# A change to a kernel

A Trainium2 kernel in raw Bass. Each change is traced through the code before it is run; then its result is given, and at the end why.

## The inputs

From the reference program:

~~~python
D_MODEL = 2048
BATCH = 1
SEQ = 256
DEPTH = 1
CHUNK = 64
N_MIXERS = 2
EPS = 1e-6
GLA_HEADS = 4
GLA_KEY_WIDTH = D_MODEL // 2
GLA_VAL_WIDTH = D_MODEL
GLA_DK = GLA_KEY_WIDTH // GLA_HEADS
GLA_DV = GLA_VAL_WIDTH // GLA_HEADS
GLA_GATE_RANK = 16
GLA_GATE_TEMP = 16.0
GLA_IN_WIDTH = 2 * GLA_KEY_WIDTH + 2 * GLA_VAL_WIDTH + GLA_GATE_RANK
S5_WIDTH = D_MODEL // 2
S5_GROUP = 16
S5_GROUPS = S5_WIDTH // S5_GROUP
S5_STATE = 64
S5_DT_MIN = 1e-3
S5_DT_MAX = 1e-1
S5_EIG_CLIP = -1e-4
MLP_HIDDEN = 4 * D_MODEL
N_HEADS = 8
HEAD_DIM = 128
ATTN_W = N_HEADS * HEAD_DIM
MOBA_BLOCK = 256
MOBA_TOPK = 3
MOBA_QCHUNK = 64
N_BUCKETS = 32
MAX_DISTANCE = 128
LRU_W = D_MODEL // 2
LRU_BLOCKS = 8
LRU_BW = LRU_W // LRU_BLOCKS
LRU_CONV = 4
LRU_C = 8.0
SC_W = D_MODEL // 2
SC_CONV = 3
D_FF = 4 * D_MODEL
N_BRANCH = 3
IN_SPLITS = (ATTN_W, ATTN_W, ATTN_W, LRU_W, LRU_W, SC_W, SC_W, SC_W, N_BRANCH * D_MODEL)
N_IN = sum(IN_SPLITS)
_drawn_inputs = setup_inputs
def setup_inputs(seed=0):
    out = dict(first_inputs(seed))
    for name, value in second_inputs(seed + 1).items():
        if name != "x":
            out[name + "_2"] = value
    return out
def setup_inputs(seed=0):
    import zlib
    import numpy as np
    out = dict(_drawn_inputs(seed))
    spreads = {}
    factors = {'gla_o_norm': 5.062,
     'mlp_norm': 2.989,
     'norm_mix_g_2': 2.793,
     'gate_b_2': 8.0,
     'rel_table_2': 6.578,
     'lru_ba_2': 64.0,
     'lru_bx_2': 28.693,
     'norm_mlp_g_2': 11.793,
     'final_g_2': 7.798,
     'lru_conv_b_2': 7.747}
    for name, (base, spread) in spreads.items():
        noise = np.random.default_rng([zlib.crc32(name.encode()), seed]).standard_normal(out[name].shape)
        drawn = base * np.exp(spread * noise) if base else spread * noise
        out[name] = __import__('jax').numpy.asarray(drawn.astype(out[name].dtype))
    for name, factor in factors.items():
        out[name] = (out[name] * factor).astype(out[name].dtype)
    return out
~~~

## The kernel

This version passes the check below. Parts that the changes do not touch are left out, as marked.

~~~python
from contextlib import ExitStack, contextmanager
import numpy as np
import concourse.bass as bass
from concourse import mybir
F32 = mybir.dt.float32
F32R = mybir.dt.float32r
ALU = mybir.AluOpType
ACT = mybir.ActivationFunctionType
AX_X = mybir.AxisListType.X
P = 128
T = 256
TT = T // P
D = 2048
KT = D // P
NB = 256
UK = 4
SLOTS = 4
SPACE = 200
PAIRS = KT // 2
EPS = 1e-6
HEADS, DK, DV, CHUNK = 4, 256, 512, 64
NCH = T // CHUNK
KEYW, VALW, RANK, TEMP = 1024, 2048, 16, 16.0
HID = 4 * D
NCK = HID // D
AH, AD = 8, 128
NBUCKET, MAXDIST = 32, 128
LW, CONV, SCONV = 1024, 4, 3
LKT = LW // P
NEG = -1e30
BW = 3 * P
STREAM = [("gk", 4, 4), ("gv", 8, 4), ("gq", 4, 4), ("gr", 8, 4), ("go", 8, 4), ("m1", 64, 4),
# ... lines 33 to 40 left out
ROUNDS = _u // SLOTS
MIX_UNITS = (4, 2, 4, 2, 4, 2)
# ... lines 43 to 46 left out
ROWS = {}
# ... lines 48 to 53 left out
ROWS_A = _r
# ... lines 55 to 59 left out
ROWS_B = _r - P
CHUNK_PAIRS = [(0, 1), (0, 2), (0, 3), (1, 2), (1, 3), (2, 3)]
class Steps:
    def __init__(self, eng, sem):
        self.eng, self.sem, self.n, self.count = eng, sem, 0, 0
    def done(self, ins):
        ins.then_inc(self.sem, 1)
        self.n, self.count = self.n + 1, self.count + 1
        self.eng.wait_ge(self.sem, self.n)
    @contextmanager
    def loop(self, lo, hi, per):
        start, count = self.n, self.count
        with self.eng.Fori(lo, hi) as i:
            self.n = start + (i - lo) * per
            yield i
            assert self.count - count == per, (self.count - count, per)
        self.n, self.count = start + (hi - lo) * per, count + (hi - lo) * per
def bucket_rows():
    dist = (T - 1) - np.arange(BW)
    n = np.maximum(dist, 0)
    exact = NBUCKET // 2
    nf = np.maximum(n, 1).astype(np.float32)
    large = exact + (np.log(nf / np.float32(exact)) / np.float32(np.log(MAXDIST / exact))
                     * np.float32(NBUCKET - exact)).astype(np.int32)
    b = np.where(n < exact, n, np.minimum(large, NBUCKET - 1))
    b = np.where(dist < 0, NBUCKET, b)
    return (np.arange(NBUCKET + 1)[:, None] == b[None, :]).astype(np.float32)
def build(nc, a, out, scratch):
    ctx = ExitStack()
    top = [4352]
    def at(name, shape, dt=F32, offset=None):
        size = -(-int(np.prod(shape[1:])) * 4 // 32) * 32
        if offset is None:
            offset = top[0]
            top[0] += size
        return nc.alloc_sbuf_tensor_at(name, shape, dt, offset=offset)
    KB = 1024
    raw = at("raw", [P, SLOTS, UK, NB])
    HIGHS, LOWS = 16, SLOTS * UK * NB + 52
    wsp = at("wsp", [P, 2 * SLOTS * UK * NB + P], F32R)
    def w_part(k, slot):
        n = UK * NB
        start = HIGHS + k * LOWS + slot * n
        return wsp[:, start:start + n].rearrange("p (t n) -> p t n", t=UK)
    def both_parts(slot, t):
        row = (slot * UK + t) * NB
        return wsp[:, HIGHS:HIGHS + 2 * LOWS].rearrange("p (k n) -> p k n", k=2)[:, :, row:row + NB]
    xs = at("xs", [P, KT, 2, T], F32R)
    arena_h = top[0]
    hs = at("hs", [P, KT, 2, T], F32R)
    xres = at("xres", [P, KT, T])
    arena_z = top[0]
    mixs = at("mixs", [P, KT, 2, T], F32R)
# ... lines 113 to 146 left out
    xpad = at("xpad", [P, 2, T + CONV - 1])
    sq = at("sq", [P, 2, 2, T])
    ssq = at("ssq", [P, 2, 2, T])
    rstd = at("rstd", [P, T])
    rres = at("rres", [P, T])
    rtmp = at("rtmp", [P, T])
    rcol = at("rcol", [P, TT])
    xsum = at("xsum", [P, TT])
    xsquare = at("xsquare", [P, D], offset=arena_m)
    par = at("par", [P, 2 * P])
    stage = at("stage", [P, 2, P], offset=arena_g + 13 * KB)
    ident = at("ident", [P, P])
    ones = at("ones", [P, P])
    cst = at("cst", [P, 2])
    gmix = at("gmix", [P, KT])
    c8 = at("c8", [P, LKT])
    lam_t = at("lam_t", [P, 3, LKT])
    segm = at("segm", [P, LKT, T], offset=arena_g)
    dec = at("dec", [P, 6, LKT])
    btot = at("btot", [P, NCH, LKT])
    glow = at("glow", [P, T], F32R, offset=arena_g + 12 * KB)
    wgu = at("wgu", [P, KEYW], F32R, offset=arena_g + 8 * KB)
    wgu_raw = at("wgu_raw", [P, KEYW], offset=arena_g + 16 * KB)
    onehot = at("onehot", [NBUCKET + 1, BW], offset=arena_h + 30 * KB)
    table = at("table", [NBUCKET + 1, AH])
    amax = at("amax", [P, 2])
    asum = at("asum", [P, 2])
    ainv = at("ainv", [P, 2])
    assert top[0] <= 229344, top[0]
    def psum(name, shape):
        return ctx.enter_context(nc.psum_tensor(name, shape, F32))
    acc = psum("acc", [P, 2, 2, 2, T])
    flat = [psum(f"misc{i}", [P, 2 * T]) for i in range(4)]
    M = [m[:].rearrange("p (a b) -> p a b", a=2) for m in flat]
    def sem(name):
        return ctx.enter_context(nc.semaphore(name))
    raw_landed = [sem(f"raw_landed{i}") for i in range(SLOTS)]
    hi_done, lo_done, unit_used = sem("hi_done"), sem("lo_done"), sem("unit_used")
    corr_ready, main_read = sem("corr_ready"), sem("main_read")
    value_ready, hi_ready, split_done = sem("value_ready"), sem("hi_ready"), sem("split_done")
    f_in, f_out = sem("f_in"), sem("f_out")
    sq_ready, ssq_done, norm_mm = sem("sq_ready"), sem("ssq_done"), sem("norm_mm")
    std_done, rstd_done, ssq_clear = sem("std_done"), sem("rstd_done"), sem("ssq_clear")
    x_landed = [sem(f"x_landed{q}") for q in range(4)]
    par_landed, wg_landed, tab_landed = sem("par_landed"), sem("wg_landed"), sem("tab_landed")
    const_done, zero_done = sem("const_done"), sem("zero_done")
    gain_landed, par_mm, par_done, x_mm = sem("gain_landed"), sem("par_mm"), sem("par_done"), sem("x_mm")
    bias_mm, bias_copied, bias_out, skew_landed = (sem("bias_mm"), sem("bias_copied"),
                                                   sem("bias_out"), sem("skew_landed"))
    bias_free = sem("bias_free")
    wg_hi, wg_ready, glow_mm, glow_corr, glow_done = (sem("wg_hi"), sem("wg_ready"), sem("glow_mm"),
                                                      sem("glow_corr"), sem("glow_done"))
    wgu_clear, wgu_hi, wgu_ready = sem("wgu_clear"), sem("wgu_hi"), sem("wgu_ready")
    gate_mm, gate_abs, gate_min, gate_ln = (sem("gate_mm"), sem("gate_abs"), sem("gate_min"),
                                            sem("gate_ln"))
    rcol_mm = sem("rcol_mm")
    x_kept, diag_ready = sem("x_kept"), sem("diag_ready")
    suffix_done, suffix_exp, dec_diff, dec_done = (sem("suffix_done"), sem("suffix_exp"),
                                                   sem("dec_diff"), sem("dec_done"))
    kd_ready, sc_mm, sc_copied, o_mm, o_copied = (sem("kd_ready"), sem("sc_mm"), sem("sc_copied"),
                                                  sem("o_mm"), sem("o_copied"))
    osum_done, onorm_mm, ostd_done = sem("osum_done"), sem("onorm_mm"), sem("ostd_done")
    qk_mm, attn_max, attn_exp, attn_ready = (sem("qk_mm"), sem("attn_max"), sem("attn_exp"),
                                             sem("attn_ready"))
    at_mm, at_copied, pv_mm, ya_hi, ya_done = (sem("at_mm"), sem("at_copied"), sem("pv_mm"),
                                               sem("ya_hi"), sem("ya_done"))
    qkv_ready, xc_ready, wax_landed = sem("qkv_ready"), sem("xc_ready"), sem("wax_landed")
    ga_mm, gx_mm, ga_act, gx_act = sem("ga_mm"), sem("gx_mm"), sem("ga_act"), sem("gx_act")
    lru_v, lru_s, lru_done, lam_in, lam_out = (sem("lru_v"), sem("lru_s"), sem("lru_done"),
                                               sem("lam_in"), sem("lam_out"))
    y_mm, y_copied, y_scaled, out_done = sem("y_mm"), sem("y_copied"), sem("y_scaled"), sem("out_done")
    act_steps, dve_steps, pool_steps = sem("act_steps"), sem("dve_steps"), sem("pool_steps")
    def prm(name, j=0, n=1):
        r = ROWS[name][0] + j
        return par[:, bass.ds(r, n)] if not isinstance(r, int) else par[:, r:r + n]
    def bc(ap, n=2):
        return ap[:].unsqueeze(1).to_broadcast([P, n, T])
    def kt_of(t, k):
        return t[:, k] if isinstance(k, int) else t[:, bass.ds(k, 1)].squeeze(1)
    def pair(t, i):
        return t[:, bass.ds(2 * i, 2)] if not isinstance(i, int) else t[:, 2 * i:2 * i + 2]
    LAST = BLOCK0["m2"] + 63
    def mlp_walk(loop, name, up, down):
        b0, r0 = BLOCK0[name], ROUND0[name]
        def go(fn, c, p, **kw):
            half = 0 if fn is up else 8
            for g in range(2):
                i = 2 * p + g
                fn(c, i, b0 + 16 * c + half + i, r0 + 16 * c + half + i, g, **kw)
        go(up, 0, 0, first=True)
        with loop(1, 4, "up") as p:
            go(up, 0, p)
        with loop(0, 4, "down") as p:
            go(down, 0, p)
        with loop(1, NCK - 1, "chunk") as c:
            with loop(0, 4, "up") as p:
                go(up, c, p)
            with loop(0, 4, "down") as p:
                go(down, c, p)
        with loop(0, 4, "up") as p:
            go(up, NCK - 1, p)
        go(down, NCK - 1, 0, last=True)
        with loop(1, 3, "last") as p:
            go(down, NCK - 1, p, last=True)
        go(down, NCK - 1, 3, last=True)
    def straight_walk(names, fn):
        for name in names:
            n = next(k for s, k, _ in STREAM if s == name)
            for i in range(n):
                fn(name, i, BLOCK0[name] + i, ROUND0[name] + i, i % 2)
    def mix_walk(loop, fn):
        b0, r0 = BLOCK0["mix"], ROUND0["mix"]
        with loop(1, 5, "mix") as m:
            u = 0
            for s in range(2):
                for j, units in enumerate(MIX_UNITS):
                    g = (6 * s + j) % 2
                    fn(j, 2 * m + (s - 2), b0 + 12 * m + (6 * s + j - 12), r0 - 9 + 9 * m, u, units, g)
                    u += units
    def units_of(round_, first, n):
        return [(round_ + (first + k) // SLOTS, (first + k) % SLOTS) for k in range(n)]
    GLA_A = ["gk", "gv", "gq", "gr"]
# ... lines 269 to 276 left out
    def _(sp):
        def load(w, row, col, rnd, slot, free=False):
            src = w[bass.ds(row, UK * P), bass.ds(col, NB)].rearrange("(t p) n -> p t n", p=P)
            if not free and not (isinstance(rnd, int) and rnd == 0):
                sp.wait_ge(lo_done, SLOTS * (rnd - 1) + slot + 1)
            sp.dma_start(raw[:, slot], src).then_inc(raw_landed[slot], 16)
        def loop(lo, hi, _):
            return sp.Fori(lo, hi)
        def block_load(w, col, rnd):
            for u in range(4):
                load(w, UK * P * u, col, rnd, u)
        def parameters(names):
            for name in names:
                r, k = ROWS[name]
                sp.dma_start(stage[r % P:r % P + k, r // P], a[name].rearrange("(r p) -> r p", p=P)).then_inc(par_landed, 16)
# ... lines 292 to 304 left out
        def straight(name, i, b, rnd, g):
            if name == "gk" and i < 2:
                return
            w, col = w_cols[name]
            block_load(a[w], col + i * NB, rnd)
        straight_walk(GLA_A + ["go"], straight)
        def up(c, i, b, rnd, g, first=False):
            block_load(w_up[0], c * D + i * NB, rnd)
        def down(c, i, b, rnd, g, last=False):
            for u in range(4):
                load(w_up[1], c * D + UK * P * u, i * NB, rnd, u)
# ... lines 316 to 322 left out
        def straight2(name, i, b, rnd, g):
            w, col = w_cols[name]
            block_load(a[w], col + i * NB, rnd)
            if (name, i) == ("k", 0):
                sp.wait_ge(unit_used, SLOTS * ROUND0["q"])
                for k, g in enumerate(("lru_wa_2", "lru_wx_2")):
                    sp.dma_start(wax[:, k], a[g].rearrange("g p n -> p g n")).then_inc(wax_landed, 16)
        straight_walk(L2_A, straight2)
        def mix(j, n, b, rnd, first, units, g):
            slots = units_of(rnd, first, units)
            if j % 2 == 0:
                for k, (r, s) in enumerate(slots):
                    load(a["w_in_2"], UK * P * k, 8192 + (j // 2) * D + n * NB, r, s)
            else:
                w = a[("w_attn_o_2", "w_lru_o_2", "w_sc_o_2")[j // 2]]
                load(w, UK * P, n * NB, *slots[1])
                load(w, 0, n * NB, *slots[0], free=True)
# ... lines 340 to 350 left out
    def _(pool):
        own = Steps(pool, pool_steps)
        own.done(pool.memset(ident[:], 0.0))
        pool.affine_select(out=ident[:], in_=ident[:], compare_op=ALU.not_equal, fill=1.0, base=0,
                           pattern=[[-1, P]], channel_multiplier=1).then_inc(const_done, 1)
        pool.memset(ones[:], 1.0).then_inc(const_done, 1)
        pool.memset(cst[:, 0:1], EPS).then_inc(const_done, 1)
        pool.memset(cst[:, 1:2], 1.0).then_inc(const_done, 1)
        for norm in range(5):
            two = norm == 2
            if norm:
                pool.wait_ge(norm_mm, norm)
                own.done(pool.memset(ssq[:], 0.0))
                with pool.Fori(0, PAIRS) as i:
                    pool.wait_ge(sq_ready, 8 * (norm - 1) + i + 1)
                    if norm > 1:
                        pool.wait_ge(ssq_done, 8 * (norm - 1) + i)
                    else:
                        pool.wait_ge(ssq_done, i)
                    for k in range(1 + two):
# ... lines 371 to 386 left out
    def _(pe):
        def loop(lo, hi, _):
            return pe.Fori(lo, hi)
        BROKEN = {"gk": (1, 2, 3), "gv": (0, 1), "gq": (0, 2, 3), "gr": (0, 1, 2, 3), "k": (1,), "v": (0,), "xr": range(4),
                  "scc": range(4), "scx": range(4), "br": (0,)}
        def spacer(to):
            pe.matmul(to[:, 0:SPACE], xs[:, 0, 0, 0:P], xs[:, 0, 0, 0:SPACE], start=True, stop=True, skip_group_check=True)
        def gemm(b, units, g, x, ready, k0=0, tokens_out=False, mid=None, before=None, mid_unit=2, spaced=False):
            if not (isinstance(b, int) and b < 2):
                pe.wait_ge(main_read, b - 1)
            for u, (rnd, slot) in enumerate(units):
                if before:
                    before(u)
                pe.wait_ge(lo_done, SLOTS * rnd + slot + 1)
                for s, v in ready(u):
                    pe.wait_ge(s, v)
                for t in range(UK):
                    k = UK * u + t
                    start, stop = k == 0, (u == len(units) - 1 and t == UK - 1)
                    for j in range(2):
                        cols = slice(j * P, j * P + P)
                        if tokens_out:
                            pe.matmul(acc[:, g, j], x[:, k0 + k, 0, cols], both_parts(slot, t), start=start,
                                      stop=False, skip_group_check=True)
                            ins = pe.matmul(acc[:, g, j, 1], x[:, k0 + k, 1, cols], w_part(0, slot)[:, t],
                                            start=False, stop=stop, skip_group_check=True)
                        else:
                            pe.matmul(acc[:, g, j], w_part(0, slot)[:, t, cols], x[:, k0 + k], start=start,
                                      stop=False, skip_group_check=True)
                            ins = pe.matmul(acc[:, g, j, 1], w_part(1, slot)[:, t, cols], x[:, k0 + k, 0],
                                            start=False, stop=stop, skip_group_check=True)
                        if t == j == 0:
                            if spaced and u == 0:
                                spacer(acc[:, g, 1, 0])
                            if mid and u == mid_unit + 1:
                                spacer(flat[1])
                ins.then_inc(unit_used, 1)
                if mid and u == mid_unit:
                    mid()
        def norm(n, two=False):
            def run():
                pe.wait_ge(ssq_done, 8 * n)
                for s, v in {1: [(ostd_done, HEADS)], 2: [(std_done, 2)], 3: [(gx_act, 4)]}[n]:
                    pe.wait_ge(s, v)
                for k in range(1 + two):
                    for j in range(2):
                        ins = pe.matmul(M[0][:, k], ones[:], ssq[:, k, j], start=(j == 0), stop=(j == 1),
                                        skip_group_check=True)
                ins.then_inc(norm_mm, 1)
            return run
        def split_upto(base):
            return lambda u: [(split_done, base + 2 * (u + 1))]
        pe.wait_ge(const_done, 2)
        pe.wait_ge(gain_landed, 16)
        pe.transpose(M[3][:, 0, 0:KT], stage[0:KT, 0], ident[0:KT, 0:KT]).then_inc(par_mm, 1)
        def inputs(u):
            for i in ((0, 1, 2, 3, 4, 5), (6, 7), (), ())[u]:
                if i % 2 == 0:
                    pe.wait_ge(x_landed[i // 2], 16)
                if i == 3:
                    pe.wait_ge(par_done, 1)
                if i >= 4:
                    pe.wait_ge(split_done, i - 3)
                    if i % 2 == 0:
                        pe.wait_ge(x_kept, i // 2 - 1)
                for t in range(2):
                    for j in range(TT):
                        k = 2 * i + t
                        ins = pe.transpose(M[i % 4][:, t, j * P:(j + 1) * P], xtok[:, j, k * P:(k + 1) * P], ident[:])
                ins.then_inc(x_mm, 1)
        def first_norm():
            pe.wait_ge(diag_ready, 1)
            pe.wait_ge(x_kept, 4)
            pe.wait_ge(const_done, 2)
            for j in range(TT):
                ins = pe.matmul(M[0][:, 0, j * P:(j + 1) * P], ones[:], h[:, 0, j * P:(j + 1) * P], start=True, stop=True,
                                skip_group_check=True)
            ins.then_inc(norm_mm, 1)
            pe.wait_ge(par_landed, 16 * (len(ROWS) - 1))
            pe.wait_ge(split_done, PAIRS)
            pe.transpose(M[3][:, 0, 0:ROWS_A], stage[0:ROWS_A, 0], ident[0:ROWS_A, 0:ROWS_A])
            pe.transpose(M[3][:, 1, 0:ROWS_B], stage[0:ROWS_B, 1], ident[0:ROWS_B, 0:ROWS_B]).then_inc(par_mm, 1)
        def hooks(name, i):
            if (name, i) == ("gv", 0):
                pe.wait_ge(zero_done, 3)
                pe.wait_ge(tab_landed, 32)
                pe.wait_ge(gate_min, 2)
                pe.wait_ge(gate_abs, 2)
                pe.matmul(flat[3][0:AH, 0:BW], table[:], onehot[:], start=True, stop=True).then_inc(bias_mm, 1)
            if (name, i) == ("gk", 1):
                pe.wait_ge(wg_ready, 1)
                for k in range(KT):
                    ins = pe.matmul(M[1], wgs[:, k].rearrange("p a b -> p (a b)"), xs[:, k], start=(k == 0),
                                    stop=(k == KT - 1), skip_group_check=True)
                ins.then_inc(glow_mm, 1)
            if name == "gk" and i in (2, 3):
                pe.wait_ge(glow_done, 1)
                pe.wait_ge(wgu_ready, 1)
                pe.wait_ge(par_done, 2)
                if i == 3:
                    pe.wait_ge(gate_min, 1)
                    pe.wait_ge(gate_abs, 1)
                for f in range(4):
                    ft = 4 * (i - 2) + f
                    ins = pe.matmul(M[2 + f // 2][:, f % 2], wgu[:, ft * P:(ft + 1) * P], glow[:],
                                    start=True, stop=True, skip_group_check=True)
                ins.then_inc(gate_mm, 1)
            step = {"gq": i, "gr": 4 + i}.get(name, 99)
            if 1 <= step <= 4:
                hd = step - 1
                pe.wait_ge(kd_ready, hd + 1)
                if hd:
                    pe.wait_ge(sc_copied, hd)
                for cs in range(NCH):
                    rows = slice((cs % 2) * CHUNK, (cs % 2) * CHUNK + CHUNK)
                    for ct in range(cs, NCH):
                        for dt in range(2):
                            if ct == cs:
                                keys = kT[:, 2 * hd + dt, cs * CHUNK:(cs + 1) * CHUNK]
                            else:
                                keys = keys_dec[:, hd % 2, dt, CHUNK_PAIRS.index((cs, ct))]
                            ins = pe.matmul(M[1][rows, cs // 2, ct * CHUNK:(ct + 1) * CHUNK], keys,
                                            qT[:, 2 * hd + dt, ct * CHUNK:(ct + 1) * CHUNK],
                                            start=(dt == 0), stop=(dt == 1), skip_group_check=True)
                ins.then_inc(sc_mm, 1)
            if 2 <= step <= 5:
                hd = step - 2
                pe.wait_ge(sc_copied, hd + 1)
                pe.wait_ge(bias_copied, 1)
                if hd:
# ... lines 517 to 535 left out
        def straight(name, i, b, rnd, g):
            mid = first_norm if (name, i) == ("gk", 1) else None
            before = inputs if (name, i) == ("gk", 0) else None
            gemm(b, units_of(rnd, 0, 4), g, xs, split_upto(PAIR0["x1"]), tokens_out=(name == "gv"), mid=mid,
                 before=before, mid_unit=3, spaced=i in BROKEN.get(name, ()))
            hooks(name, i)
        straight_walk(GLA_A, straight)
        def out_proj(name, x, base):
            r0, b0 = ROUND0[name], BLOCK0[name]
            with pe.Fori(0, 4) as p:
                for g in range(2):
                    gemm(b0 + 2 * p + g, units_of(r0 + 2 * p + g, 0, 4), g, x, split_upto(base))
        out_proj("go", hs, PAIR0["gr"])
        def mlp(name, x_base, h_base, norm_no, final):
            def up(c, i, b, rnd, g, first=False):
                gemm(b, units_of(rnd, 0, 4), g, xs, split_upto(x_base),
                     mid=norm(norm_no) if first and g == 0 else None)
            def down(c, i, b, rnd, g, last=False):
                gemm(b, units_of(rnd, 0, 4), g, hs, split_upto(h_base + 8 * c), spaced=last and final and not (isinstance(i, int) and i < 2))
                if last and final:
                    y_transpose(i)
            mlp_walk(loop, name, up, down)
        def y_transpose(i):
            if isinstance(i, int) and i == 0:
                return
            pe.wait_ge(value_ready, FINAL0 - PAIRS + i)
            if not (isinstance(i, int) and i == 1):
                pe.wait_ge(y_copied, i - 1)
            for t in range(2):
                for j in range(TT):
                    ins = pe.transpose(M[1][:, j, t * P:(t + 1) * P], h[:, t, j * P:(j + 1) * P], ident[:])
            ins.then_inc(y_mm, 1)
        mlp("m1", PAIR0["xm1"], PAIR0["h1"], 1, False)
        def hooks2(name, i):
# ... lines 570 to 601 left out
            if 4 <= s < 12:
# ... lines 603 to 609 left out
                for j in range(2):
                    ins = pe.matmul(M[0][:, j], wax[:, kind, 2 * li + j], xc[:, 2 * li + j], start=True, stop=True,
                                    skip_group_check=True)
                ins.then_inc(gx_mm if kind else ga_mm, 1)
        def straight2(name, i, b, rnd, g):
            mid = norm(2, two=True) if (name, i) == ("q", 0) else None
            gemm(b, units_of(rnd, 0, 4), g, xs, split_upto(PAIR0["x2"]), tokens_out=(name == "v"), mid=mid,
                 spaced=i in BROKEN.get(name, ()))
            hooks2(name, i)
        straight_walk(L2_A, straight2)
        def mix(j, n, b, rnd, first, units, g):
            if j % 2 == 0:
                gemm(b, units_of(rnd, first, units), g, xs, lambda u: [])
            else:
                x, k0 = ((hs, 0), (hs, LKT), (ycs, 0))[j // 2]
                gemm(b, units_of(rnd, first, units), g, x,
                     lambda u: [(split_done, PAIR0["mix"])] + ([(ya_done, AH)] if j == 1 else []), k0=k0)
        mix_walk(loop, mix)
        out_proj("lo", mixs, PAIR0["mix"])
# ... lines 629 to 631 left out
        for j in range(TT):
            for k in range(2):
                ins = pe.matmul(M[0][:, 0, 2 * j:2 * j + 2], ssq[:, 0, k, j * P:(j + 1) * P], ones[:, 0:2], start=(k == 0),
                                stop=(k == 1), skip_group_check=True)
        ins.then_inc(norm_mm, 1)
    def look_ahead(rnd, first, n):
        return units_of(rnd + 1, first, n)
    def is_past_end(rnd):
        return isinstance(rnd, int) and rnd >= ROUNDS
    @block.scalar
    def _(act):
        own = Steps(act, act_steps)
        PER = {"up": 0, "down": 0, "chunk": 0, "last": 0, "mix": 0}
        def loop(lo, hi, kind):
            return own.loop(lo, hi, PER[kind])
        def split_hi(rnd, slot):
            if is_past_end(rnd):
                return
            act.wait_ge(raw_landed[slot], 16 * (rnd + 1))
            if not (isinstance(rnd, int) and rnd == 0):
                act.wait_ge(unit_used, SLOTS * (rnd - 1) + slot + 1)
            act.activation(w_part(0, slot), raw[:, slot], ACT.Copy).then_inc(hi_done, 1)
        def evac(b, rnd, first, n, g):
            ahead = look_ahead(rnd, first, n)
            for r, s in ahead[:-1]:
                split_hi(r, s)
            r, s = units_of(rnd, first, n)[-1]
            act.wait_ge(unit_used, SLOTS * r + s + 1)
            act.activation(corr[:, g], acc[:, g, :, 1], ACT.Copy).then_inc(corr_ready, 1)
            split_hi(*ahead[-1])
        def emit(pair_no, dst, i, src=h):
            act.wait_ge(value_ready, pair_no + 1 - PAIRS)
            act.activation(pair(dst, i)[:, :, 0], src[:], ACT.Copy).then_inc(hi_ready, 1)
        def squares(n, i, gain=None):
            if not (n == 1 and isinstance(i, int) and i == 0):
                act.wait_ge(ssq_done, 8 * (n - 1) + i)
            ins = act.activation(sq[:, 0], pair(xres, i), ACT.Square)
            if gain:
                for j in range(2):
                    ins = act.activation(sq[:, 1, j], kt_of(xres, 2 * i + j), ACT.Square, scale=prm(gain, 2 * i + j))
            ins.then_inc(sq_ready, 1)
        def function(no, func, biases=None):
            act.wait_ge(f_in, no + 1)
            if biases is None:
                act.activation(fo[:], z[:], func).then_inc(f_out, 1)
            else:
                for j in range(2):
                    ins = act.activation(fo[:, j], z[:, j], func, bias=biases[j])
                ins.then_inc(f_out, 1)
        def std(n):
            act.wait_ge(norm_mm, n + 1)
            act.activation(rtmp[:], M[0][:, 0], ACT.Sqrt, scale=1.0 / D, bias=cst[:, 0:1]).then_inc(std_done, 1)
            if n == 2:
                act.wait_ge(rstd_done, 3)
                act.activation(rtmp[:], rstd[:], ACT.Sqrt, scale=1.0 / D, bias=cst[:, 0:1]).then_inc(std_done, 1)
        act.dma_start(stage[0:KT, 0], a["gla_norm"].rearrange("(r p) -> r p", p=P)).then_inc(gain_landed, 16)
        act.wait_ge(par_done, 1)
        for i in range(PAIRS):
            act.wait_ge(x_mm, i + 1)
            for j in range(2):
                ins = act.activation(xs[:, 2 * i + j, 0], M[i % 4][:, j], ACT.Copy, scale=prm("gla_norm", 2 * i + j))
            if i % 2 == 1:
                ins = act.activation(xres[:, 2 * i:2 * i + 2], M[i % 4], ACT.Copy)
            ins.then_inc(hi_ready, 1)
            if i % 2 == 1:
                split_hi(0, i // 2)
        act.wait_ge(const_done, 4)
        def first_evac(g):
            def token_squares(j):
                for q in range(4):
                    act.wait_ge(x_landed[q], 16)
                own.done(act.activation(xsquare[:], xtok[:, j], ACT.Square, accum_out=xsum[:, j:j + 1]))
            split_hi(1, 0)
            split_hi(1, 1)
            token_squares(0)
            split_hi(1, 2)
            token_squares(1)
            split_hi(1, 3)
            act.activation(rcol[:], xsum[:], ACT.Sqrt, scale=1.0 / D, bias=cst[:, 0:1]).then_inc(std_done, 1)
            act.wait_ge(unit_used, SLOTS)
            act.activation(corr[:, g], acc[:, g, :, 1], ACT.Copy).then_inc(corr_ready, 1)
        def gla_hooks(name, i):
            if (name, i) == ("gv", 0):
                act.wait_ge(bias_mm, 1)
                act.activation(bias_rows[:], flat[3][0:AH, 0:BW], ACT.Copy).then_inc(bias_copied, 1)
            block = {"gv": i, "gq": 8 + i}.get(name, 0)
            if 1 <= block <= AH:
                hd = block - 1
                act.wait_ge(bias_copied, 1)
                act.dma_start(scratch[hd * P * BW:(hd + 1) * P * BW].rearrange("(h p n) -> h p n", h=1, p=P),
                              bias_rows[hd:hd + 1].unsqueeze(1).to_broadcast([1, P, BW])).then_inc(bias_out, 16)
            if (name, i) == ("gk", 0):
                act.wait_ge(wg_landed, 80)
                act.wait_ge(zero_done, 1)
                act.activation(wgs[:, :, 0:3, 0:RANK], wg_raw[:].unsqueeze(2).to_broadcast([P, KT, 3, RANK]),
                               ACT.Copy).then_inc(wg_hi, 1)
            if (name, i) == ("gk", 1):
                act.wait_ge(glow_mm, 1)
                act.activation(fo[:, 0], M[1][:, 1], ACT.Copy).then_inc(glow_corr, 1)
                act.activation(wgu[:], wgu_raw[:], ACT.Copy).then_inc(wgu_hi, 1)
                act.wait_ge(zero_done, 3)
                act.dma_start(table[0:NBUCKET], a["rel_table_2"]).then_inc(tab_landed, 16)
                act.dma_start(onehot[:], a["onehot"]).then_inc(tab_landed, 16)
            if name == "gk" and i in (2, 3):
                act.wait_ge(gate_mm, i - 1)
                for f in range(4):
                    ft = 4 * (i - 2) + f
                    ins = act.activation(lat[:, ft], M[2 + f // 2][:, f % 2], ACT.Abs, bias=prm("gla_b_gate", ft))
                ins.then_inc(gate_abs, 1)
            if (name, i) == ("gv", 4):
                own.done(act.activation(lam_t[:, 0], prm("lru_lambda_2", 0, LKT), ACT.Abs))
                act.activation(lam_t[:, 1], lam_t[:, 0], ACT.Exp, scale=-1.0).then_inc(lam_in, 1)
            if (name, i) == ("gv", 0):
                act.wait_ge(gate_abs, 2)
                own.done(act.activation(lat[:], lat[:], ACT.Exp, scale=-1.0))
                act.activation(lat[:], lat[:], ACT.Ln, bias=cst[:, 1:2]).then_inc(gate_ln, 1)
            if (name, i) == ("gv", 3):
                act.wait_ge(suffix_done, 1)
                act.activation(lat[:], lat[:], ACT.Exp, scale=1.0 / TEMP).then_inc(suffix_exp, 1)
                act.wait_ge(dec_diff, 1)
                act.activation(dec[:], dec[:], ACT.Exp, scale=1.0 / TEMP).then_inc(dec_done, 1)
            step = {"gq": i, "gr": 4 + i}.get(name, 99)
            if 1 <= step <= 4:
# ... lines 755 to 758 left out
                for rows, s, t0 in ((slice(0, 64), 0, 0), (slice(64, P), 0, 64), (slice(0, 64), 1, 128),
                                    (slice(64, P), 1, 192)):
                    ins = act.activation(scores_sb[rows, hd % 2, s, t0:T], M[1][rows, s, t0:T], ACT.Copy)
                ins.then_inc(sc_copied, 1)
            if 3 <= step <= 6:
                hd = step - 3
                act.wait_ge(onorm_mm, hd + 1)
                act.activation(rtmp[:], M[0][:, 0], ACT.Sqrt, scale=1.0 / DV, bias=cst[:, 0:1]).then_inc(ostd_done, 1)
            if 2 <= step <= 5:
                hd = step - 2
# ... lines 769 to 771 left out
                for k in range(2):
                    act.activation(osb[:, 4 * hd + 2 * k:4 * hd + 2 * k + 2], M[2 + k], ACT.Copy)
                    ins = act.activation(osq[:, 2 * k:2 * k + 2], M[2 + k], ACT.Square)
                ins.then_inc(o_copied, 1)
        def gla(name, i, b, rnd, g):
            if (name, i) == ("gk", 0):
                first_evac(g)
            else:
                evac(b, rnd, 0, 4, g)
            if name == "gr":
                function(FUN0["gr"] + i, ACT.Sigmoid)
                if i == 0:
                    act.wait_ge(bias_out, 16 * AH)
                emit(PAIR0["gr"] + i, hs, i)
            gla_hooks(name, i)
        straight_walk(GLA_A, gla)
        def out_proj(name, pairs0, norm_no):
            with own.loop(0, 4, 0) as p:
                for g in range(2):
                    i = 2 * p + g
                    evac(BLOCK0[name] + i, ROUND0[name] + i, 0, 4, g)
                    emit(pairs0 + i, xs, i)
                    squares(norm_no, i)
        out_proj("go", PAIR0["xm1"], 1)
        def mlp(name, h_base, norm_no, then):
            def up(c, i, b, rnd, g, first=False):
                evac(b, rnd, 0, 4, g)
                if first and g == 0:
                    std(norm_no)
                emit(h_base + 8 * c + i, hs, i, src=z)
            def down(c, i, b, rnd, g, last=False):
                evac(b, rnd, 0, 4, g)
                if last:
                    then(i)
            mlp_walk(loop, name, up, down)
        def to_second(i):
            emit(PAIR0["x2"] + i, xs, i)
            squares(2, i, gain="final_norm")
        mlp("m1", PAIR0["h1"], 1, to_second)
        def l2_hooks(name, i):
# ... lines 812 to 815 left out
            def weights():
                act.wait_ge(attn_max, s + 1)
                act.activation(attn[:, 0:P], attn[:, 0:P], ACT.Exp, bias=amax[:, 0:1], accum_out=asum[:, 0:1])
                act.activation(attn[:, P:BW], attn[:, P:BW], ACT.Exp, bias=amax[:, 1:2],
                               accum_out=asum[:, 1:2]).then_inc(attn_exp, 1)
            if 1 <= s <= AH:
                act.wait_ge(at_mm, s)
                if s > 1:
                    act.wait_ge(pv_mm, s - 1)
                act.activation(attnT[:], flat[2][:, 0:BW], ACT.Copy).then_inc(at_copied, 1)
            if 2 <= s <= AH + 1:
                act.wait_ge(pv_mm, s - 1)
                act.activation(hs[:, s - 2, 0], M[3][:, 0], ACT.Copy).then_inc(ya_hi, 1)
            if s < AH and not (s >= 4 and s % 2):
                weights()
# ... lines 831 to 860 left out
        def second(name, i, b, rnd, g):
            evac(b, rnd, 0, 4, g)
            if (name, i) == ("q", 0):
                std(2)
            if name == "br":
                function(FUN0["br"] + i, ACT.Gelu_apprx_tanh)
                emit(PAIR0["yb"] + i, hs, 4 + i)
            if name == "scb":
                emit(PAIR0["yc"] + i, ycs, i)
            l2_hooks(name, i)
        straight_walk(L2_A, second)
        def mix(j, n, b, rnd, first, units, g):
            evac(b, rnd, first, units, g)
            if j % 2 == 0:
                function(FUN0["gate"] + 3 * n + j // 2, ACT.Sigmoid,
                         [prm("gate_b_2", (j // 2) * KT + 2 * n + k) for k in range(2)])
            if j == 5:
                emit(PAIR0["mix"] + n, mixs, n)
        mix_walk(loop, mix)
        out_proj("lo", PAIR0["xm2"], 3)
        def y_copy(i):
            if isinstance(i, int) and i == 0:
                return
            act.wait_ge(y_mm, i)
            act.activation(ytok[:, :, bass.ds(NB * (i - 1), NB)], M[1], ACT.Copy).then_inc(y_copied, 1)
        def to_output(i):
            act.wait_ge(value_ready, FINAL0 + i + 1 - PAIRS)
            squares(4, i)
            y_copy(i)
        mlp("m2", PAIR0["h2"], 3, to_output)
        y_copy(PAIRS)
        act.wait_ge(norm_mm, 5)
        act.activation(rcol[:], M[0][:, 0, 0:4:2], ACT.Sqrt, scale=1.0 / D, bias=cst[:, 0:1]).then_inc(std_done, 1)
    @block.vector
    def _(dve):
        own = Steps(dve, dve_steps)
        UP, DOWN, LASTD, MIX = 2, 2, 2, 8
        PER = {"up": UP, "down": DOWN, "chunk": 4 * UP + 4 * DOWN, "last": LASTD, "mix": MIX}
        def loop(lo, hi, kind):
            return own.loop(lo, hi, PER[kind])
        def split_lo(rnd, slot):
            if is_past_end(rnd):
                return
            dve.wait_ge(hi_done, SLOTS * rnd + slot + 1)
            dve.tensor_tensor(w_part(1, slot), raw[:, slot], w_part(0, slot).bitcast(F32),
                              ALU.subtract).then_inc(lo_done, 1)
        def take(b, rnd, first, n, g, then=None):
            for r, s in look_ahead(rnd, first, n)[:-1]:
                split_lo(r, s)
            if then:
                then()
            dve.wait_ge(corr_ready, b + 1)
            dve.tensor_tensor(z[:], acc[:, g, :, 0], corr[:, g], ALU.add).then_inc(main_read, 1)
            dve.wait_ge(main_read, b + 1)
        def last_split(rnd, first, n):
            split_lo(*look_ahead(rnd, first, n)[-1])
        def emit(pair_no, dst, i, src=h):
            dve.wait_ge(hi_ready, pair_no + 1)
            dve.tensor_tensor(pair(dst, i)[:, :, 1], src[:], pair(dst, i)[:, :, 0].bitcast(F32),
                              ALU.subtract).then_inc(split_done, 1)
            dve.wait_ge(split_done, pair_no + 1)
        def gained(i, gain):
            for j in range(2):
                g = gmix[:, bass.ds(2 * i + j, 1)] if gain == "gmix" else prm(gain, 2 * i + j)
                ins = dve.tensor_scalar(h[:, j], kt_of(xres, 2 * i + j), g, None, ALU.mult)
            ins.then_inc(value_ready, 1)
        def scaled(dst, factor=1.0):
            return dve.scalar_tensor_tensor(out=dst, in0=z[:], scalar=factor, in1=bc(rstd), op0=ALU.mult, op1=ALU.mult)
        dve.wait_ge(par_mm, 1)
        dve.tensor_copy(par[:, 0:KT], M[3][:, 0, 0:KT]).then_inc(par_done, 1)
        dve.wait_ge(par_done, 1)
        for i in range(PAIRS):
            dve.wait_ge(hi_ready, i + 1)
            for j in range(2):
                ins = dve.scalar_tensor_tensor(out=xs[:, 2 * i + j, 1], in0=M[i % 4][:, j], scalar=prm("gla_norm", 2 * i + j),
                                               in1=xs[:, 2 * i + j, 0].bitcast(F32), op0=ALU.mult, op1=ALU.subtract)
            ins.then_inc(split_done, 1)
            if i % 2 == 0:
                dve.tensor_copy(xres[:, 2 * i:2 * i + 2], M[i % 4]).then_inc(x_kept, 1)
            else:
                split_lo(0, i // 2)
        def first_take(g):
            for u in range(4):
                split_lo(1, u)
            dve.wait_ge(std_done, 1)
            own.done(dve.reciprocal(rcol[:], rcol[:]))
            dve.wait_ge(const_done, 1)
            for j in range(TT):
                ins = dve.tensor_scalar(h[:, 0, j * P:(j + 1) * P], ident[:], rcol[:, j:j + 1], None, ALU.mult)
            ins.then_inc(diag_ready, 1)
            dve.wait_ge(corr_ready, 1)
            dve.tensor_tensor(z[:], acc[:, g, :, 0], corr[:, g], ALU.add).then_inc(main_read, 1)
            dve.wait_ge(main_read, 1)
        def first_keys():
            dve.wait_ge(norm_mm, 1)
            dve.tensor_copy(rstd[:], M[0][:, 0]).then_inc(rstd_done, 1)
            dve.wait_ge(rstd_done, 1)
            own.done(scaled(kT[:, 0:2]))
            parameters()
        def parameters():
            dve.wait_ge(par_mm, 2)
            dve.tensor_copy(par[:, KT:ROWS_A], M[3][:, 0, KT:ROWS_A])
            dve.tensor_copy(par[:, P:P + ROWS_B], M[3][:, 1, 0:ROWS_B]).then_inc(par_done, 1)
            dve.wait_ge(par_done, 2)
            dve.tensor_scalar(prm("lru_bx_2", 0, LKT), prm("lru_bx_2", 0, LKT), 0.5, None, ALU.mult)
            dve.tensor_tensor(gmix[:], prm("final_norm", 0, KT), prm("norm_mix_g_2", 0, KT), ALU.mult)
            own.done(dve.tensor_scalar(lam_t[:, 2], prm("lru_lambda_2", 0, LKT), -1.0, 0.0, ALU.mult, ALU.max))
        def softplus():
            dve.wait_ge(lam_in, 1)
            e, s1, s2 = lam_t[:, 1], lam_t[:, 0], c8[:]
            own.done(dve.tensor_scalar(s1, e, 2.0, None, ALU.add))
            own.done(dve.reciprocal(s1, s1))
            own.done(dve.tensor_tensor(s1, s1, e, ALU.mult))
            own.done(dve.tensor_tensor(s2, s1, s1, ALU.mult))
            own.done(dve.tensor_scalar(e, s2, 1.0 / 15, 1.0 / 13, ALU.mult, ALU.add))
            for k in (11, 9, 7, 5, 3, 1):
                own.done(dve.tensor_tensor(e, e, s2, ALU.mult))
                own.done(dve.tensor_scalar(e, e, 1.0 / k, None, ALU.add))
            own.done(dve.tensor_tensor(e, e, s1, ALU.mult))
            own.done(dve.scalar_tensor_tensor(out=e, in0=e, scalar=2.0, in1=lam_t[:, 2], op0=ALU.mult, op1=ALU.add))
            dve.tensor_scalar(c8[:], e, -8.0, None, ALU.mult).then_inc(lam_out, 1)
        def gla_hooks(name, i):
            if (name, i) == ("gv", 5):
                softplus()
            if (name, i) == ("gk", 0):
                dve.wait_ge(wg_hi, 1)
                dve.tensor_tensor(wgs[:, :, 3, 0:RANK], wg_raw[:], wgs[:, :, 0, 0:RANK].bitcast(F32),
                                  ALU.subtract).then_inc(wg_ready, 1)
            if (name, i) == ("gk", 1):
                dve.wait_ge(glow_corr, 1)
                own.done(dve.tensor_tensor(fo[:, 1], M[1][:, 0], fo[:, 0], ALU.add))
                own.done(dve.tensor_tensor(fo[:, 1], fo[:, 1], rstd[:], ALU.mult))
                own.done(dve.tensor_copy(glow[:], fo[:, 1]))
                low = slice(32, 32 + RANK)
                dve.tensor_tensor(glow[low], fo[low, 1], glow[low].bitcast(F32), ALU.subtract).then_inc(glow_done, 1)
                low = slice(64, 64 + RANK)
                dve.wait_ge(wgu_hi, 1)
# ... lines 998 to 1044 left out
        def inv_rms(std_no):
            dve.wait_ge(std_done, std_no)
            dve.reciprocal(rstd[:], rtmp[:]).then_inc(rstd_done, 1)
            dve.wait_ge(rstd_done, std_no)
        def gla(name, i, b, rnd, g):
            if (name, i) == ("gk", 0):
                first_take(g)
                gla_hooks(name, i)
                return
            take(b, rnd, 0, 4, g, first_keys if (name, i) == ("gk", 1) else None)
            if name == "gk":
                own.done(scaled(kT[:, 2 * i:2 * i + 2]))
# ... lines 1057 to 1077 left out
        def add_residual(i):
            own.done(dve.tensor_tensor(pair(xres, i), pair(xres, i), z[:], ALU.add))
        def out_proj(name, pairs0, gain):
            with own.loop(0, 4, 2) as p:
                for g in range(2):
                    i = 2 * p + g
                    take(BLOCK0[name] + i, ROUND0[name] + i, 0, 4, g)
                    add_residual(i)
                    gained(i, gain)
                    last_split(ROUND0[name] + i, 0, 4)
                    emit(pairs0 + i, xs, i)
        out_proj("go", PAIR0["xm1"], "mlp_norm")
        def mlp(name, h_base, std_no, gain, pairs0):
            def up(c, i, b, rnd, g, first=False):
                take(b, rnd, 0, 4, g)
                if first and g == 0:
                    inv_rms(std_no)
                own.done(scaled(h[:]))
                dve.scalar_tensor_tensor(out=z[:], in0=h[:], scalar=0.0, in1=h[:], op0=ALU.max,
                                         op1=ALU.mult).then_inc(value_ready, 1)
                last_split(rnd, 0, 4)
                emit(h_base + 8 * c + i, hs, i, src=z)
            def down(c, i, b, rnd, g, last=False):
                take(b, rnd, 0, 4, g)
                add_residual(i)
                if last:
                    if pairs0 == FINAL0 and not (isinstance(i, int) and i == 0):
                        dve.wait_ge(y_mm, i)
                    gained(i, gain)
                last_split(rnd, 0, 4)
                if last and pairs0 != FINAL0:
                    emit(pairs0 + i, xs, i)
            mlp_walk(loop, name, up, down)
        mlp("m1", PAIR0["h1"], 2, "gmix", PAIR0["x2"])
        def l2_hooks(name, i):
            if name == "q":
                for kt in range(4 * i, 4 * i + 4):
                    ins = dve.scalar_tensor_tensor(out=xres[:, kt], in0=xres[:, kt], scalar=prm("final_norm", kt), in1=rres[:],
                                                   op0=ALU.mult, op1=ALU.mult)
                own.done(ins)
# ... lines 1118 to 1121 left out
            if s < AH:
                dve.wait_ge(qk_mm, s + 1)
                if s == 0:
                    dve.wait_ge(skew_landed, 16 * AH)
                else:
                    dve.wait_ge(at_mm, s)
                dve.scalar_tensor_tensor(out=attn[:, 0:P], in0=flat[1][:, 0:P], scalar=AD ** -0.5, in1=skew[:, s, P:T],
# ... lines 1129 to 1158 left out
        def conv(dst, j, width, weight, shift, bias=None):
            for k in range(width):
                src = xpad[:, j, shift + k:shift + k + T]
                if k == 0:
                    w = prm(weight[0], weight[1])
                    if bias is not None:
                        ins = dve.tensor_scalar(dst, src, w, bias, ALU.mult, ALU.add)
                    else:
                        ins = dve.tensor_scalar(dst, src, w, None, ALU.mult)
                else:
                    ins = dve.scalar_tensor_tensor(out=dst, in0=src, scalar=prm(weight[0], weight[1] + k * LKT), in1=dst,
                                                   op0=ALU.mult, op1=ALU.add)
# ... lines 1171 to 1173 left out
        def second(name, i, b, rnd, g):
# ... lines 1175 to 1184 left out
            if name in ("q", "k"):
                scaled(pair(q2 if name == "q" else k2, i)).then_inc(qkv_ready, 1)
                dve.wait_ge(qkv_ready, i + 1 + (4 if name == "k" else 0))
            if name == "v":
                if i == 0:
# ... lines 1190 to 1227 left out
        def mix(j, n, b, rnd, first, units, g):
# ... lines 1229 to 1234 left out
            elif branch == 0:
                own.done(dve.tensor_tensor(h[:], z[:], fo[:], ALU.mult))
            else:
                own.done(dve.tensor_tensor(z[:], z[:], fo[:], ALU.mult))
                ins = dve.tensor_tensor(h[:], h[:], z[:], ALU.add)
                if branch == 2:
                    ins.then_inc(value_ready, 1)
                else:
                    own.done(ins)
            last_split(rnd, first, units)
# ... lines 1245 to 1257 left out
NAMES = ["x", "gla_norm", "gla_w_in", "gla_w_gate_up", "gla_b_gate", "gla_o_norm", "gla_w_out", "mlp_norm",
# ... lines 1259 to 1261 left out
def kernel(**inputs):
# ... lines 1263 to 1277 left out
    for name, v in arrays.items():
        aps[name[3:]] = nc.dram_tensor(name, v.shape, mybir.dt.from_np(v.dtype), kind="ExternalInput").ap()
    out = nc.dram_tensor("out_dram", (T, D), F32, kind="ExternalOutput").ap()
    scratch = nc.dram_tensor("bias_scratch", (AH * P * BW,), F32, kind="Internal").ap()
# ... lines 1282 to 1286 left out
~~~

## The check

Each version is built for the chip and then run in the instruction-level simulator with its race detector on. The run must end, and the outputs must be finite and agree with the reference within bounds. A version can fail by a data race, a semaphore race, a deadlock, NaN or inf, wrong values, a read of memory that it has not written, or a refusal by the build. The simulator fills memory that was never written with NaN and refuses most reads of bytes that still belong to an earlier tile. The race detector takes semaphore waits and drains, with what follows from them, as order. Queue order serves between TensorE's matmuls and transposes, except in the row-tile case below; on another engine it does not order a compute instruction's write after an earlier compute instruction's read, whatever the distance. It also counts as data races, when nothing orders them, two engines on one PSUM bank and 32-partition quadrant, reads included; two matmuls from different row tiles of one tiling mode into one bank and quadrant; and two Pool instructions in which different Q7 cores both read or both write the same 16 partitions, the cores being counted from each operand's start partition. A wait on an engine's compute instruction covers its earlier compute instructions. Most reads of SBUF or PSUM bytes last written under another tensor's name are refused, padding included.

## Change 1, to the kernel above

~~~diff
--- before.py
+++ after.py
@@ -200,7 +200,7 @@
     gate_mm, gate_abs, gate_min, gate_ln = (sem("gate_mm"), sem("gate_abs"), sem("gate_min"),
                                             sem("gate_ln"))
     rcol_mm = sem("rcol_mm")
-    x_kept, diag_ready = sem("x_kept"), sem("diag_ready")
+    x_kept, x_kept_act, diag_ready = sem("x_kept"), sem("x_kept_act"), sem("diag_ready")
     suffix_done, suffix_exp, dec_diff, dec_done = (sem("suffix_done"), sem("suffix_exp"),
                                                    sem("dec_diff"), sem("dec_done"))
     kd_ready, sc_mm, sc_copied, o_mm, o_copied = (sem("kd_ready"), sem("sc_mm"), sem("sc_copied"),
@@ -448,7 +448,9 @@
                 if i >= 4:
                     pe.wait_ge(split_done, i - 3)
                     if i % 2 == 0:
-                        pe.wait_ge(x_kept, i // 2 - 1)
+                        pe.wait_ge(x_kept_act, i // 2 - 1)
+                    else:
+                        pe.wait_ge(x_kept, (i - 3) // 2)
                 for t in range(2):
                     for j in range(TT):
                         k = 2 * i + t
@@ -457,6 +459,7 @@
         def first_norm():
             pe.wait_ge(diag_ready, 1)
             pe.wait_ge(x_kept, 4)
+            pe.wait_ge(x_kept_act, 4)
             pe.wait_ge(const_done, 2)
             for j in range(TT):
                 ins = pe.matmul(M[0][:, 0, j * P:(j + 1) * P], ones[:], h[:, 0, j * P:(j + 1) * P], start=True, stop=True,
@@ -685,17 +688,19 @@
                 act.wait_ge(rstd_done, 3)
                 act.activation(rtmp[:], rstd[:], ACT.Sqrt, scale=1.0 / D, bias=cst[:, 0:1]).then_inc(std_done, 1)
         act.dma_start(stage[0:KT, 0], a["gla_norm"].rearrange("(r p) -> r p", p=P)).then_inc(gain_landed, 16)
+        act.wait_ge(const_done, 4)
+        act.activation(xsum[:, 0:1], cst[:, 0:1], ACT.Copy)
         act.wait_ge(par_done, 1)
         for i in range(PAIRS):
             act.wait_ge(x_mm, i + 1)
             for j in range(2):
                 ins = act.activation(xs[:, 2 * i + j, 0], M[i % 4][:, j], ACT.Copy, scale=prm("gla_norm", 2 * i + j))
-            if i % 2 == 1:
-                ins = act.activation(xres[:, 2 * i:2 * i + 2], M[i % 4], ACT.Copy)
             ins.then_inc(hi_ready, 1)
-            if i % 2 == 1:
+            if i % 2 == 0:
                 split_hi(0, i // 2)
-        act.wait_ge(const_done, 4)
+            else:
+                act.wait_ge(split_done, i)
+                act.activation(xres[:, 2 * i - 2:2 * i], M[(i - 1) % 4], ACT.Copy).then_inc(x_kept_act, 1)
         def first_evac(g):
             def token_squares(j):
                 for q in range(4):
@@ -936,9 +941,9 @@
                                                in1=xs[:, 2 * i + j, 0].bitcast(F32), op0=ALU.mult, op1=ALU.subtract)
             ins.then_inc(split_done, 1)
             if i % 2 == 0:
+                split_lo(0, i // 2)
+            else:
                 dve.tensor_copy(xres[:, 2 * i:2 * i + 2], M[i % 4]).then_inc(x_kept, 1)
-            else:
-                split_lo(0, i // 2)
         def first_take(g):
             for u in range(4):
                 split_lo(1, u)
~~~

### Trace

1. The hunks in order.
- Hunk 1: adds the semaphore `x_kept_act`.
- Hunk 2, PE `inputs`: transposes i=4, 6 wait on `x_kept_act` ≥ 1, 2; i=5, 7 wait on `x_kept` ≥ 1, 2. Banks `M[0..3]`.
- Hunk 3, `first_norm`: adds `x_kept_act` ≥ 4.
- Hunk 4, ScalarE: `const_done` ≥ 4 moves up; a new Copy writes `xsum[:, 0:1]` from `cst[:, 0:1]`; `split_hi(0, i // 2)` moves to even i; at odd i ScalarE waits `split_done` ≥ i and copies `M[(i-1) % 4]` into `xres[:, 2i-2:2i]`.
- Hunk 5, VectorE: `split_lo(0, i // 2)` at even i; the copy of `M[i % 4]` into `xres` at odd i.

2. Coverage of `xres`. ScalarE at i=1, 3, 5, 7 writes pairs 0, 2, 4, 6 from `M[0], M[2], M[0], M[2]`. VectorE writes pairs 1, 3, 5, 7 from `M[1], M[3], M[1], M[3]`. All 16 k-tiles are written once. Each `misc` tensor is 512 fp32 per partition, one 2 KiB bank.

3. Do two engines meet on one bank? The Trainium skill, PSUM — Partial Sum Buffer, states that any two engines on one bank and quadrant collide, reads against reads included.
- Even pair p: ScalarE reads `M[p%4]` for the high part and increments `hi_ready` to p+1. VectorE waits `hi_ready` ≥ p+1, reads the bank, and increments `split_done` to p+1. ScalarE at i=p+1 waits `split_done` ≥ i = p+1 and then copies. For p=0 the wait is 1; for p=6 it is 7. VectorE has no further read of that bank for pair p.
- Odd pair i: ScalarE reads, then `hi_ready` = i+1; both VectorE reads follow that wait. ScalarE's `xres` copy at the same trip uses the other bank, `M[(i-1)%4]`.
The `hi_ready` and `split_done` waits separate every pair of readers.

4. Does PE overwrite a bank before its last reader finishes?
- i=3 writes `M[3]` after `par_done` ≥ 1, unchanged.
- i=4 writes `M[0]`: `split_done` ≥ 1 and `x_kept_act` ≥ 1, the ScalarE copy of pair 0.
- i=5 writes `M[1]`: `x_kept` ≥ (5−3)//2 = 1, the VectorE copy of pair 1, which follows `hi_ready` ≥ 2.
- i=6 writes `M[2]`: `x_kept_act` ≥ 2, pair 2.
- i=7 writes `M[3]`: `x_kept` ≥ 2, pair 3.
Each count names exactly the previous tenant's final copy.

5. Later writers of these banks. `first_norm` writes `M[0]` after `x_kept_act` ≥ 4 and `M[3]` after `x_kept` ≥ 4 (pair 7's copy). It runs as `mid` of ("gk", 1) at u=3; `mid_unit + 1` = 4 is never reached, so no spacer writes `flat[1]` there. The ("gk", 1) hook writes `M[1]` after `first_norm`, so pair 5's copy (`x_kept` = 3) is covered. The ("gk", 2) gate matmuls into `M[2]`, `M[3]` are issued later still, behind `x_kept_act` ≥ 4, pair 6's copy.

6. Can the new order deadlock? PE at u=0 issues transposes 0 to 5, then waits `lo_done` ≥ 1 and `split_done` ≥ 2.
- ScalarE i=0 needs `x_mm` 1, then `raw_landed[0]` ≥ 16; round 0 loads wait on no `lo_done`. VectorE i=0 gives `split_done` 1, then `split_lo(0, 0)` on `hi_done` 1.
- ScalarE i=1 needs `x_mm` 2 and `split_done` 1, giving `x_kept_act` 1; PE i=4 proceeds. VectorE i=1 gives `split_done` 2 and `x_kept` 1; PE i=5 proceeds.
- u=1: PE i=6 needs `split_done` 3 and `x_kept_act` 2 (ScalarE i=3, needing `x_mm` 4); i=7 needs `split_done` 4 and `x_kept` 2. All depend on transposes 0 to 3 and `raw_landed[1]`.
- Last trips: `lo_done` 4 comes at VectorE i=6; ScalarE i=7 needs `x_mm` 8 and `split_done` 7.
- The early `const_done` ≥ 4 depends on Pool's first five instructions, which wait on Pool alone.
The DMA issue order for `x` and the round 0 weights lies in left-out lines 292 to 304. The printed waits form no cycle. `hi_done` and `lo_done` still count slots 0 to 3 in order.

7. The new Copy: legal, and is its source written? SBUF fp32 [128, 1] to SBUF on ScalarE. `cst[:, 0:1]` is the third `const_done` increment, covered by the wait for 4 on the line above.

8. Is the new write of `xsum[:, 0:1]` ordered with the next access? The Copy carries no `then_inc`. The next writer is `token_squares(0)`, through `accum_out=xsum[:, 0:1]`, also on ScalarE; this is write after write, and a chain of semaphores is sought. ScalarE's i=0 activations come after the Copy and increment `hi_ready` to 1; the check lets a wait on a compute instruction cover the engine's earlier compute instructions. VectorE waits `hi_ready` ≥ 1 and increments `split_done` to 1. ScalarE waits `split_done` ≥ 1 at i=1, well before `first_evac`. The new `act.wait_ge(split_done, i)` therefore closes it. If the accumulator output added onto old contents, the excess would be EPS = 1e-6 in a sum of 2048 squares; in the passing version `xsum` has no printed earlier writer, so old contents are not used.

9. Readers of ScalarE's `xres` pairs. Before, `hi_ready` carried that copy; now `x_kept_act` does. VectorE's first printed reader is `add_residual` in "go". The chain: PE waits `x_kept_act` ≥ 4, increments `norm_mm` to 1, and `first_keys` waits `norm_mm` ≥ 1 on VectorE. VectorE's own odd-pair copies are covered by its later `wait_ge(main_read, 1)` on its own instruction.

10. `xtok` placement is in left-out lines 113 to 146, and so is the value of `arena_m`, the offset of `xsquare`. `token_squares` now follows `split_done` ≥ 7, a wait ScalarE lacked before; ScalarE's last `xres` copy still precedes it in issue, and its timing relative to `xtok` readers gains order, since pair 6's copy follows `x_mm` ≥ 8.

11. Semaphore races. `x_kept_act` has one incrementing engine and reaches 4; `x_kept` likewise. `split_done` values 1 to 8 come from VectorE's loop alone. `const_done` ≥ 4 is the full printed count. The printed list holds about 75 semaphores against 256 in hardware; the builder's own ceiling is unseen.

12. Weighing. No fault was found in the printed lines. The riskiest new access is ScalarE's delayed read of `M[(i-1) % 4]`, closed against VectorE by `act.wait_ge(split_done, i)` and against PE by the `x_kept_act` waits in `inputs` and `first_norm`. Next is the unsignalled `xsum` write, closed by the `hi_ready` to `split_done` chain. Remaining risk sits in unseen aliasing and would show as a data race. The version is expected to pass.

Verdict before the run: it passes the check (chance of passing: 88 in 100).

### Result

The version passed the check.

## Why change 1 passed

A near version failed with a data race:

~~~text
PsumBankConflict: PSUM bank conflict (core 0): DVE READ(misc1) and the earlier Activation READ(misc1) both use PSUM bank 5, partitions 0-31, and nothing orders them: the earlier instruction is Activation instruction #8 and engine DVE is only synchronized with Activation instructions through #7.
Prior Instruction I-11182 : ACT Activation out=[dt.float32@xres_53_set+512:[[4096, 128], [1, 512]]] in=[dt.float32@misc1_set:[[512, 128], [1, 512]], 0, 1, 0] func=ActivationFunctionType.Copy  update:S[x_kept_act]++1
[cut]
~~~

From that version to this one:

~~~diff
--- before.py
+++ after.py
@@ -449,7 +449,7 @@
                     pe.wait_ge(split_done, i - 3)
                     if i % 2 == 0:
-                        pe.wait_ge(x_kept, i // 2 - 1)
+                        pe.wait_ge(x_kept_act, i // 2 - 1)
                     else:
-                        pe.wait_ge(x_kept_act, (i - 3) // 2)
+                        pe.wait_ge(x_kept, (i - 3) // 2)
                 for t in range(2):
                     for j in range(TT):
@@ -700,5 +700,6 @@
                 split_hi(0, i // 2)
             else:
-                act.activation(xres[:, 2 * i:2 * i + 2], M[i % 4], ACT.Copy).then_inc(x_kept_act, 1)
+                act.wait_ge(split_done, i)
+                act.activation(xres[:, 2 * i - 2:2 * i], M[(i - 1) % 4], ACT.Copy).then_inc(x_kept_act, 1)
         def first_evac(g):
             def token_squares(j):
@@ -943,5 +944,5 @@
                 split_lo(0, i // 2)
             else:
-                dve.tensor_copy(xres[:, 2 * i - 2:2 * i], M[(i - 1) % 4]).then_inc(x_kept, 1)
+                dve.tensor_copy(xres[:, 2 * i:2 * i + 2], M[i % 4]).then_inc(x_kept, 1)
         def first_take(g):
             for u in range(4):
~~~

The most exposed spot is the copy of each transposed pair from its PSUM bank into `xres`. The deciding rule is stated in the check and in the Trainium skill, PSUM — Partial Sum Buffer: two engines on one bank and quadrant collide, reads against reads included. Message and page agree.

In the near version ScalarE copied `M[i % 4]` at odd i, after `ins.then_inc(hi_ready, 1)`. VectorE waits only on `hi_ready` before its `scalar_tensor_tensor` reads of that bank, so the copy was uncovered. The message names `misc1` on both engines and `x_kept_act` on the ScalarE copy; the offset +512 is 2 × 256 elements, pair 1. Instruction #8 fits: the `xsum` Copy, two high parts, `split_hi(0, 0)`, two high parts, then the copy, if one earlier instruction is counted (likely the DMA issue). The original kernel read the same bank on ScalarE, but that copy itself carried the `hi_ready` increment.

Here ScalarE copies the previous pair, `M[(i - 1) % 4]`, behind `act.wait_ge(split_done, i)`, which is VectorE's last read of that bank. VectorE copies `M[i % 4]` after `hi_ready` ≥ i+1, ScalarE's last read. The PE waits are swapped to match, so i=4 waits for pair 0's copy on `x_kept_act`. Not run on a chip.

The trace in hindsight. The forecast was right. Step 3 decided it: it paired `act.wait_ge(split_done, i)` with VectorE's last read of the even bank and named reads against reads as the rule, the fault the near version shows. Two details are false. Step 11's "about 75 semaphores" is low, as the printed list holds 94 with `x_kept_act`, counting four each for `raw_landed` and `x_landed`. Step 10's "gains order" is no gain from `x_mm` ≥ 8, since ScalarE already waited for that count at i=7 before the change. Steps 6 and 10 rested on left-out lines. The pass settles DMA order, aliasing of `xtok` and `xsquare`, the semaphore ceiling and the unsignalled `xsum` write, for the simulator.

To carry over. When a PSUM evacuation copy is moved off the instruction that carries the hand-over semaphore, list every reader of that bank per engine and find the wait between each engine's last read and the other's first, reads included; then match TensorE's overwrite wait to the engine that now reads last.
